# A change to a kernel

A Trainium2 kernel in raw Bass. Each change is traced through the code before it is run; then its result is given, and at the end why.

## The inputs

From the reference program:

~~~python
D_MODEL = 1024
BATCH = 1
SEQ = 1024
DEPTH = 2
CTX_LEN = 256
GRID_W = 64
D_MIX = D_MODEL
N_GROUPS = 4
GROUP_W = D_MIX // N_GROUPS
HEAD_DIM = 64
GROUP_HEADS = GROUP_W // HEAD_DIM
NORM_EPS = 1e-6
CONV_W = GROUP_W
MLA_HEADS = GROUP_HEADS
MLA_NOPE = HEAD_DIM
MLA_ROPE = HEAD_DIM // 2
MLA_QK = MLA_NOPE + MLA_ROPE
MLA_V = HEAD_DIM
MLA_W = MLA_HEADS * MLA_V
KV_RANK = D_MODEL // 8
ROPE_BASE = 10000.0
Q_BLOCK = 128
RWKV_HEADS = GROUP_HEADS
RWKV_N = HEAD_DIM
RWKV_W = GROUP_W
DECAY_LORA = 64
ICLR_LORA = 64
GATE_LORA = 128
RWKV_GN_EPS = 64e-5
RET_HEADS = GROUP_HEADS
RET_DK = HEAD_DIM
RET_DV = HEAD_DIM
RET_W = GROUP_W
RET_CHUNK = 128
RET_THETA_BASE = 10000.0
N_EXP = 16
CAP_FACTOR = 2
EXP_FF = D_MODEL
COLS_CONV = 3 * CONV_W
COLS_MLA = MLA_HEADS * MLA_QK + KV_RANK + MLA_ROPE
COLS_RWKV = 3 * RWKV_W + DECAY_LORA + ICLR_LORA + GATE_LORA
COLS_RET = 4 * RET_W
IN_COLS = COLS_CONV + COLS_MLA + COLS_RWKV + COLS_RET
~~~

The reference program's inputs, by name, type and shape:

~~~text
x: float32 [1, 1024, 1024]
c: float32 [1, 1024]
ctx: float32 [1, 256, 1024]
c_ctx: float32 [1024]
w_ada: float32 [2, 1024, 6144]
b_ada: float32 [2, 6144]
g_norm1: float32 [2, 1024]
g_norm2: float32 [2, 1024]
w_in: float32 [2, 1024, 3360]
w_out: float32 [2, 1024, 1024]
conv_w: float32 [2, 3, 256]
g_out_conv: float32 [2, 256]
g_kv_norm: float32 [2, 128]
w_uk: float32 [2, 128, 256]
w_uv: float32 [2, 128, 256]
g_q_norm: float32 [2, 96]
g_k_norm: float32 [2, 96]
g_out_mla: float32 [2, 256]
rwkv_mu: float32 [2, 1024]
rwkv_w0: float32 [2, 2, 256]
rwkv_w2: float32 [2, 2, 64, 256]
rwkv_a0: float32 [2, 2, 256]
rwkv_a2: float32 [2, 2, 64, 256]
rwkv_g2: float32 [2, 128, 256]
rwkv_k_k: float32 [2, 256]
rwkv_k_a: float32 [2, 256]
rwkv_r_k: float32 [2, 256]
g_ln_x: float32 [2, 256]
g_ret_norm: float32 [2, 256]
w_router: float32 [2, 1024, 16]
b_router: float32 [2, 16]
w_gate: float32 [2, 16, 1024, 1024]
w_up: float32 [2, 16, 1024, 1024]
w_down: float32 [2, 16, 1024, 1024]
~~~

## The kernel

This version passes the check below. Parts that the changes do not touch are left out, as marked.

~~~python
from contextlib import ExitStack
import numpy as np
import concourse.bass as bass
from concourse import mybir
ALU = mybir.AluOpType
ACT = mybir.ActivationFunctionType
F32 = mybir.dt.float32
I32 = mybir.dt.int32
U32 = mybir.dt.uint32
AX_X = mybir.AxisListType.X
P = 128
D = 1024
KT = D // P
# ... lines 14 to 16 left out
NCT = CTX // P
# ... lines 18 to 21 left out
HD = 64
# ... lines 23 to 26 left out
NE, FF = 16, 1024
CAPX, CAPC = 2 * SEQ // NE, 2 * CTX // NE
# ... lines 29 to 40 left out
    def up(self, n=1):
        self.made += n
        return self.sem, n
    def at(self, k):
        return self.sem, self.base + k
# ... lines 46 to 69 left out
def constants():
# ... lines 71 to 74 left out
    after, from_ = i[:, None] % CH > j[None, :], i[:, None] % CH >= j[None, :]
# ... lines 76 to 93 left out
    sc = HD ** -0.5
# ... lines 95 to 141 left out
        self.nc, self.g, self.I, self.blocks, self.bank, self.ring = nc, g, I, blocks, bank, ring
# ... lines 143 to 145 left out
        self.rows = self.bias
        sg = g.sg
# ... lines 148 to 185 left out
def stage_project(nc, g, I, l, M, need_ctx):
    sg, ps, hT, yT = g.sg, g.ps, g.hT, g.yT
# ... lines 188 to 190 left out
    NG, RW = len(groups), 2
# ... lines 192 to 214 left out
    A_, B_, C_, D_ = range(4)
    P1, P2, P6, P5, P7, P4, P3 = range(1, 8)
    C11, C22, C21, C12 = range(1, 5)
    T1, T2, T3, T4 = range(1, 5)
    S1, S2, S3, S4 = range(1, 5)
    with ExitStack() as cx:
        sb = Bufs(nc, cx, f"p{l}")
        w = [first_weights(g), sb("w", [P, KT, 512])]
        S = sb("S", [P, 3, 4, SEQ // 2])
# ... lines 224 to 246 left out
        def product_at(u, p):
            return pm.at(7 * u + p)
        def joined_at(u, c):
            return wd_.at(4 * u + c)
# ... lines 251 to 254 left out
        with nc.Block() as block:
# ... lines 256 to 273 left out
            def _(pe):
# ... lines 275 to 293 left out
                def product(n, j, b, x, y, first, last):
                    cols = slice(j * P, (j + 1) * P)
# ... lines 296 to 351 left out
            def _(act):
# ... lines 353 to 372 left out
                def parts(n, u):
# ... lines 374 to 408 left out
            def _(dve):
                link = linker(dve, chain)
                def hidden_sum(i):
                    if i in (S2, S4):
                        dve.wait_ge(*sd.at(i - 1))
                    a, b, op = {S1: (token_half(hT, 0, 1), token_half(hT, 1, 1), ALU.add),
                                S2: (hsum(S1), token_half(hT, 0, 0), ALU.subtract),
                                S3: (token_half(hT, 0, 0), token_half(hT, 0, 1), ALU.subtract),
                                S4: (token_half(hT, 1, 0), hsum(S2), ALU.subtract)}[i]
                    nc.vector.tensor_tensor(hsum(i), a, b, op).then_inc(*sd.up())
# ... lines 419 to 440 left out
                def joined(n, j, c):
                    u = u_of[n, j]
                    dve.wait_ge(*product_at(u, {C11: P2, C22: P5, C21: P4, C12: P3}[c]))
                    dve.wait_ge(*tcd.at(3 * u + {C11: 1, C12: 2, C21: 3, C22: 3}[c]))
                    if groups[n][2] == "tok" and c == C11:
                        s = tok_slots(n) + 1 + j
                        if s >= 2:
                            dve.wait_ge(*st[s % 2].at(zo_dmas(s // 2)))
                    dst, wd = target(n, j, c)
                    b = {C11: B_, C22: D_, C21: C_, C12: D_}[c]
                    nc.vector.tensor_tensor(dst, tc[:, 1 if c == C12 else 0, 0:wd], ps[:, b, 0:wd],
                                            ALU.subtract if c == C21 else ALU.add).then_inc(*wd_.up())
                def conv(n):
                    i, part = divmod(n, 5)
# ... lines 455 to 504 left out
                for u, (n, j) in enumerate(units):
                    more = u == last_u[n] and n + 1 < NG
# ... lines 507 to 565 left out
def stage_project_mla(nc, g, I, l, S, need_ctx):
    sg, ps, hT = g.sg, g.ps, g.hT
# ... lines 568 to 571 left out
    with ExitStack() as cx:
# ... lines 573 to 594 left out
        first = l == 0
# ... lines 596 to 963 left out
def stage_mla_attend(nc, g, I, l, S, need_ctx):
    sg, ps, yT = g.sg, g.ps, g.yT
# ... lines 966 to 984 left out
    with ExitStack() as cx:
# ... lines 986 to 994 left out
        sc, mxd, ex, tg = sg("at_sc"), sg("at_mx"), sg("at_ex"), sg("at_st")
        te_a, te_d, pv, ote = sg("evac_a"), sg("evac_d"), sg("at_pv"), sg("at_ote")
        otr, od, ytr, ye = sg("at_otr"), sg("at_od"), sg("transposed"), sg("at_ye")
# ... lines 998 to 1002 left out
        with nc.Block() as block:
# ... lines 1004 to 1008 left out
            def _(pe):
                def scores(u, i):
                    t, h, _ = units[u]
                    parts = score_parts(u)
# ... lines 1013 to 1129 left out
def stage_retention(nc, g, I, l, R_rwkv, need_ctx):
    sg, ps, yT = g.sg, g.ps, g.yT
    t_first = 0 if need_ctx else NCT
    with ExitStack() as cx:
# ... lines 1134 to 1293 left out
        sg.settle(stage_over=False)
        sc, ptd, om, sqd, od, ytr, ye, sbd = (sg(n) for n in ("at_sc", "at_ex", "at_pv", "at_ote", "normed", "transposed", "evac_a", "rt_sb"))
# ... lines 1296 to 1423 left out
def stage_rwkv_prep(nc, g, I, l, R, p):
    sg, ps, M = g.sg, g.ps, R["M"]
# ... lines 1426 to 1448 left out
    with nc.Block() as block:
# ... lines 1450 to 1462 left out
        def _(pe):
# ... lines 1464 to 1505 left out
            for n in range(DB - 1):
                for d in range(2):
                    j, cols = step(d, n)
# ... lines 1509 to 1555 left out
        def _(dve):
# ... lines 1557 to 1603 left out
            for n in range(DB - 1):
                for d in range(2):
                    j, cols = step(d, n)
# ... lines 1607 to 1612 left out
                for d in range(2):
                    j, cols = step(d, n)
# ... lines 1615 to 1622 left out
def stage_rwkv_scan(nc, g, I, l, R, p, need_ctx):
    sg, ps, M, yT = g.sg, g.ps, R["M"], g.yT
    KR, BK, ET, TD, BT = R["KR"], R["BK"], R["ET"], R["TD"], R["BYTOK"]
    order = [list(range(NT)), [1, 0] + list(range(NT - 1, NCT - 1, -1))]
    chunks = [[0, 1], [1, 0]]
    DD = (0, 1)
    HALF = [slice(0, CH), slice(CH, P)]
    with ExitStack() as cx:
# ... lines 1631 to 1633 left out
        TS = [sb(f"TS{d}", [P, 2, 2, CH]) for d in DD]
# ... lines 1635 to 1639 left out
        S = [sb(f"S{d}", [P, 3, CH]) for d in DD]
# ... lines 1641 to 1647 left out
        umm, ue, smm, su, ye = sig("umm"), sig("ue"), sig("smm"), sig("su"), sig("ye")
# ... lines 1649 to 1656 left out
        def rows(d, s, a):
            return BT[0 if a == 3 else d][:, order[d][s], a]
        with nc.Block() as block:
# ... lines 1660 to 1767 left out
            def _(dve):
# ... lines 1769 to 1805 left out
                def level_t(d, s, v):
# ... lines 1807 to 1809 left out
                    T2 = TS[d][:, a:2].rearrange("p a u n -> p (a u n)")
# ... lines 1811 to 1890 left out
    sg, ps, M = g.sg, g.ps, R["M"]
# ... lines 1892 to 1975 left out
def stage_out(nc, g, I, l, need_ctx):
    sg, ps, yT, M = g.sg, g.ps, g.yT, g.M
    pairs = [(t, t + 1) for t in range(0 if need_ctx else NCT, NT, 2)]
    N = len(pairs)
    order = [t for a, b in pairs for t in (b, a)]
    A_, B_, C_, D_ = 0, 1, 2, 3
    P1, P2, P6, P5, P7, P4, P3 = range(1, 8)
    S1, S2, S3, S4 = range(4)
    C11, C22, C21, C12 = range(1, 5)
    with ExitStack() as cx:
        sb = Bufs(nc, cx, f"o{l}")
        rows = sb("rows", [P, 2, 3, D])
# ... lines 1988 to 1994 left out
        hT2 = sb("hT2", [P, KT, P])
# ... lines 1996 to 1999 left out
        part = sb("part", [P, 2, 512])
# ... lines 2001 to 2004 left out
        T1, T2, T4 = (ws[:, i] for i in range(3))
        T3 = B12
# ... lines 2007 to 2025 left out
        xd, sqd, hd, tr, te = sg("coef"), sg("sq_done"), sg("normed"), sg("transposed"), sg("evac_a")
        lm, lte, sm, lgd, exd, afd, at, ae = sg("ro_lm"), sg("ro_lte"), sg("ro_sm"), sg("ro_lg"), sg("ro_ex"), sg("ro_aff"), sg("ro_at"), sg("ro_ae")
        xs, hs = [sg(f"out_slot{i}") for i in range(2)], [sg(f"out_slot{2 + i}") for i in range(2)]
        def product_at(j, p):
            return pm.at(7 * j + p)
        def joined_at(j, c):
            return cd.at(4 * j + c)
        with nc.Block() as block:
            @block.sync
            def _(sp):
# ... lines 2036 to 2046 left out
                for j in range(N):
                    if j:
                        for m in (2 * j, 2 * j + 1):
                            sp.wait_ge(*xd.at(m - 1))
                            sp.dma_start(xi_[:, m % 2], g.x_rows(I, l, order[m])).then_inc(*x_in[m % 2].up(16))
# ... lines 2052 to 2060 left out
            def _(pool):
                def new_rows(m):
                    pool.wait_ge(*xd.at(m + 1))
                    pool.dma_start(g.sum_rows(l)[order[m] * P - tok0:order[m] * P - tok0 + P], xo[:, m % 2]).then_inc(*xs[m % 2].up(16))
# ... lines 2065 to 2067 left out
                def normed_rows(m):
                    pool.wait_ge(*hd.at(m + 1))
                    pool.dma_start(g.h2[order[m] * P - tok0:order[m] * P - tok0 + P], h2[:, m % 2]).then_inc(*hs[m % 2].up(16))
# ... lines 2071 to 2081 left out
            def _(pe):
# ... lines 2083 to 2086 left out
                def turned(m):
                    pe.wait_ge(*hd.at(m + 1))
# ... lines 2089 to 2106 left out
                for j in range(N + 1):
# ... lines 2108 to 2115 left out
                    if on:
                        if j:
                            pe.wait_ge(*joined_at(j - 1, C11))
# ... lines 2119 to 2123 left out
                    if on:
                        pe.wait_ge(*tcd.at(3 * j + 1))
                        pe.wait_ge(*xsd.at(4 * j + S2 + 1))
# ... lines 2127 to 2131 left out
                    if on:
                        if j:
                            pe.wait_ge(*joined_at(j - 1, C12))
# ... lines 2135 to 2141 left out
                    if on:
                        pe.wait_ge(*tcd.at(3 * j + 2))
                        pe.wait_ge(*xsd.at(4 * j + S3 + 1))
# ... lines 2145 to 2150 left out
                    if on:
                        if j:
                            pe.wait_ge(*joined_at(j - 1, C21))
# ... lines 2154 to 2158 left out
                    if on:
                        pe.wait_ge(*joined_at(j, C22))
                        pe.wait_ge(*xsd.at(4 * j + S4 + 1))
# ... lines 2162 to 2167 left out
            def _(dve):
                link = linker(dve, chain)
                def token_sums(j, some):
                    if j >= 2:
                        dve.wait_ge(*product_at(j - 2, P3))
                    a11, a12, a21, a22 = (rows_of(j, r, k) for r in range(2) for k in range(2))
# ... lines 2174 to 2179 left out
                def weight_sum(i):
# ... lines 2181 to 2184 left out
                    to, a, b = ((T1, B12, B11), (T2, B22, T1), (T3, B22, B12), (T4, T2, B21))[i]
                    nc.vector.tensor_tensor(to, a, b, ALU.subtract).then_inc(*td.up())
                def joined(j, c):
                    dve.wait_ge(*product_at(j, {C11: P2, C22: P5, C21: P4, C12: P3}[c]))
                    dve.wait_ge(*tcd.at(3 * j + {C11: 1, C22: 3, C21: 3, C12: 3}[c]))
                    if c in (C11, C22) and j:
                        s = 0 if c == C22 else 1
                        dve.wait_ge(*xs[s].at(16 * j))
                    slot, half = {C11: (1, 0), C12: (1, 1), C21: (0, 0), C22: (0, 1)}[c]
                    b = {C11: B_, C22: D_, C21: C_, C12: D_}[c]
                    nc.vector.tensor_tensor(xo[:, slot, 512 * half:512 * half + 512], part[:, 1 if c == C12 else 0], ps[:, b],
                                            ALU.subtract if c == C21 else ALU.add).then_inc(*cd.up())
                def rows_out(m):
                    s = 1 if order[m] < NCT else 0
                    dve.wait_ge(*joined_at(m // 2, C12 if m % 2 else C21))
# ... lines 2200 to 2211 left out
                def shifted(m):
                    s = 1 if order[m] < NCT else 0
                    nc.vector.tensor_tensor(h2[:, m % 2], h2[:, m % 2], rows[:, s, 1], ALU.add).then_inc(*hd.up())
                def softmax(m):
# ... lines 2216 to 2218 left out
                    nc.vector.tensor_scalar(lg[:], lg[:], st[:, m % 2, 2:3], None, ALU.subtract).then_inc(*lgd.up())
# ... lines 2220 to 2222 left out
                def affinities(m):
                    dve.wait_ge(*at.at(m + 1))
                    nc.vector.tensor_copy(affinity_rows(g, order[m]), ps[0:NE, 7, P:2 * P]).then_inc(*ae.up())
# ... lines 2226 to 2270 left out
            def _(act):
                def partial(j, p, i):
                    act.wait_ge(*product_at(j, p))
                    if p == P1 and j:
                        act.wait_ge(*joined_at(j - 1, C21))
                    if p == P6 and j:
                        act.wait_ge(*joined_at(j - 1, C12))
                    if p == P7:
                        act.wait_ge(*joined_at(j, C11))
                    nc.scalar.copy(part[:, i], ps[:, A_]).then_inc(*tcd.up())
# ... lines 2281 to 2285 left out
                def turned_copy(m):
                    act.wait_ge(*tr.at(m + 1))
                    nc.scalar.copy(hT2[:].rearrange("p k n -> p (k n)"), bank(ps, 4, D)).then_inc(*te.up())
                def router_copy(m):
                    act.wait_ge(*lm.at(m + 1))
                    nc.scalar.copy(lgT[:], ps[:, 4, 0:P]).then_inc(*lte.up())
# ... lines 2292 to 2294 left out
                for j in range(N + 1):
# ... lines 2296 to 2300 left out
                    if on:
                        partial(j, P1, 0)
                    if j:
                        turned_copy(b)
                    if on:
                        partial(j, P6, 1)
# ... lines 2307 to 2309 left out
                        turned_copy(a)
                    if on:
                        partial(j, P7, 0)
                    if j:
                        router_copy(a)
# ... lines 2315 to 2326 stand in the diff
def keep_busy(nc, g, n):
    for _ in range(n):
        nc.tensor.matmul(g.ps[:, 7, 0:3 * P], g.ident, g.tabs, start=True, stop=True)
def stage_topk(nc, g, I, l, need_ctx):
    sg, ps = g.sg, g.ps
    HALF = SEQ // 2
    NP = 64 + NE if need_ctx else 32 + NE
    A, B, C = slice(0, NE), slice(32, 32 + NE), slice(64, 64 + NE)
# ... lines 2335 to 2400 left out
        sg.settle()
def stage_moe(nc, g, I, l, need_ctx):
    sg, ps = g.sg, g.ps
    RW, w = MOE_RW, g.moe_w
    A_, B_, C_, D_, CB, CD, YB = 0, 1, 2, 3, 4, 5, 6
# ... lines 2406 to 2411 stand in the diff
        xe = sb("xe", [P, 2, D])
        xT = sb("xT", [P, 2, KT, P])
        xs = sb("xs", [P, 4, 4, HF])
        t2 = sb("t2", [P, 2, 4, 512])
        part = sb("part", [P, 2, 512])
        cb = sb("cb", [P, 2, 2, 512])
        hid = sb("hid", [P, FF])
        hT2 = sb("hT2", [P, KT, P])
        ye = sb("ye", [P, D])
        rows = sb("rows", [P, D])
        small = sg("small_in")
        w_in = [sg(f"w_slot{i}") for i in range(RW)]
        ga, sc = [sg(f"moe_gather{b}") for b in range(2)], sg("moe_scatter")
        pm, td, xsd, tcd, cd = sg("moe_pm"), sg("moe_wsum"), sg("moe_xsum"), sg("moe_part"), sg("moe_join")
        xtr, xte, hs, hd, htr, he, dm, yd = (sg(n) for n in ("moe_xtr", "moe_xte", "moe_silu", "moe_hid", "moe_htr", "moe_hte", "moe_dm", "moe_ye"))
        chain, achain, tf = sg("dve_chain"), sg("moe_achain"), sg("moe_tfirst")
        if need_ctx:
            xc = sb("xc", [CAPC, D])
            xTc = sb("xTc", [P, KT, CAPC])
            gu = sb("gu", [P, 512])
            hTc = sb("hTc", [P, 4, 2, CAPC])
            yc = sb("yc", [P, 256])
            rowc = sb("rowc", [P, 256])
# ... lines 2435 to 2445 stand in the diff
        def joined_at(e, c):
            return cd.at(4 * e + c)
        def tokens(e, k, r):
# ... lines 2449 to 2454 stand in the diff
                sp.dma_start(rows[:], row(g.mod[l, 0, 5 * D:6 * D])).then_inc(*small.up(16))
                if need_ctx:
# ... lines 2457 to 2467 stand in the diff
                        sp.wait_ge(*product_at(eo, {"11": P5, "12": P7, "21": P4, "22": P3}[name[1:]]))
                    load_expert_part(sp, g, I, l, j)
            @block.gpsimd
            def _(pool):
                def gather(e):
# ... lines 2473 to 2487 left out
                for e in range(NE):
# ... lines 2489 to 2492 left out
                    pool.wait_ge(*yd.at(e + 1))
                    if e:
                        pool.wait_ge(*sc.at(16 * e))
                    pool.indirect_dma_start(dst, bass.IndirectOffsetOnAxis(ap=g.tok[:, 0, e:e + 1], axis=0), ye[:], None,
                                            compute_op=ALU.add).then_inc(*sc.up(16))
                    if need_ctx:
                        pool.wait_ge(*ydc.at(e + 1))
                        if e:
                            pool.wait_ge(*scc.at(16 * e))
                        pool.indirect_dma_start(dst.rearrange("t (q f) -> (t q) f", q=4), bass.IndirectOffsetOnAxis(ap=g.tok4[:, e:e + 1], axis=0),
                                                yc[:], None, compute_op=ALU.add).then_inc(*scc.up(16))
                pool.wait_ge(*sc.at(16 * NE))
                if need_ctx:
                    pool.wait_ge(*scc.at(16 * NE))
            @block.tensor
            def _(pe):
                def x_transposes(e, half):
                    if half == 0:
# ... lines 2511 to 2516 stand in the diff
                        ins = nc.tensor.transpose(ps[:, C_, k * P:(k + 1) * P], xe[:, e % 2, (4 * half + k) * P:(4 * half + k + 1) * P], g.ident)
                    ins.then_inc(*xtr.up())
                def c_transposes(e):
                    pe.wait_ge(*gac.at(16 * (e + 1)))
                    if e:
                        pe.wait_ge(*xtec.at(e))
                    if e >= 2:
                        pe.wait_ge(*ydc.at(e - 1))
                    for k in range(KT):
                        ins = nc.tensor.transpose(ps[:, CD, 256 + k * CAPC:256 + (k + 1) * CAPC], xc[:, k * P:(k + 1) * P], g.ident[0:CAPC, 0:CAPC])
                    ins.then_inc(*xtrc.up())
                def product(b, x, weights, first):
                    for k in range(4):
                        for q in range(2):
                            ins = nc.tensor.matmul(ps[HF * q:HF * q + HF, b, :], x[:, k], weights[q][:, k], start=(first and k == 0), stop=(k == 3),
                                                   skip_group_check=True)
# ... lines 2533 to 2539 left out
                def first_products(e):
                    pe.wait_ge(*xte.at(2 * e + 1))
                    if e:
                        pe.wait_ge(*tcd.at(3 * e))
                    product(A_, tokens(e, 0, 0), raw(e, "11"), True)
                    pe.wait_ge(*xte.at(2 * e + 2))
                    if e:
                        pe.wait_ge(*joined_at(e - 1, C11))
                    product(B_, tokens(e, 1, 0), raw(e, "21"), True)
                def context_products(e):
                    pe.wait_ge(*xtec.at(e + 1))
                    if e:
                        pe.wait_ge(*chd.at(e))
                    for half in range(2):
                        parts = [raw(e, f"{half + 1}1"), raw(e, f"{half + 1}2")]
                        for k in range(4):
                            for q in range(4):
                                ins = nc.tensor.matmul(ps[32 * q:32 * q + 32, CB, :], xTc[:, 4 * half + k], parts[q % 2][q // 2][:, k],
                                                       start=(half == 0 and k == 0), stop=(half == 1 and k == 3))
                    ins.then_inc(*cgu.up())
                def context_turned(e):
                    pe.wait_ge(*cev.at(e + 1))
                    for i in range(4):
                        ins = nc.tensor.transpose(ps[:, CB, i * P:(i + 1) * P], gu[:, i * P:(i + 1) * P], g.ident)
                    ins.then_inc(*ctr.up())
                def hidden_turned(e, half):
                    pe.wait_ge(*hd.at(2 * e + 1 + half))
                    for k in range(4):
                        ins = nc.tensor.transpose(ps[:, C_ + half, k * P:(k + 1) * P], hid[:, (4 * half + k) * P:(4 * half + k + 1) * P], g.ident)
                    ins.then_inc(*htr.up())
                def other_products(e):
                    more = e + 1 < NE
                    pe.wait_ge(*tcd.at(3 * e + 1))
                    pe.wait_ge(*xsd.at(4 * e + S2 + 1))
                    pe.wait_ge(*td.at(8 * e + 4 if e else 2))
                    product(A_, xs[:, S2], [t2[:, 0], t2[:, 1]], False)
# ... lines 2576 to 2581 stand in the diff
                        if need_ctx:
                            c_transposes(e + 1)
                    pe.wait_ge(*tcd.at(3 * e + 2))
                    pe.wait_ge(*xsd.at(4 * e + S3 + 1))
                    pe.wait_ge(*td.at(8 * e + 6))
                    product(A_, xs[:, S3], summed(e, "12"), False)
                    if more:
                        pe.wait_ge(*xte.at(2 * e + 4))
                    pe.wait_ge(*td.at(8 * e + 8))
                    product(C_, tokens(e, 1, 1), summed(e, "21"), True)
                    pe.wait_ge(*joined_at(e, C22))
                    pe.wait_ge(*xsd.at(4 * e + S4 + 1))
                    product(D_, xs[:, S4], summed(e, "22"), False)
                keep_busy(nc, g, 10)
                x_transposes(0, 0)
                x_transposes(0, 1)
                if need_ctx:
                    c_transposes(0)
                first_products(0)
# ... lines 2601 to 2612 stand in the diff
                    if e:
                        pe.wait_ge(*yd.at(e))
                    for half in range(2):
                        if half and e + 1 == NE:
                            hidden_turned(e, 1)
                        pe.wait_ge(*he.at(2 * e + half + 1))
                        for c in range(2):
                            name = f"d{2 * half + c}"
                            quarter_in(pe, name, e)
                            for k in range(4):
# ... lines 2623 to 2641 stand in the diff
                def x_copy(e, half):
                    act.wait_ge(*xtr.at(2 * e + half + 1))
                    nc.scalar.copy(xT[:, e % 2, 4 * half:4 * half + 4].rearrange("p k n -> p (k n)"), ps[:, C_]).then_inc(*xte.up())
                def c_copy(e):
                    act.wait_ge(*xtrc.at(e + 1))
                    nc.scalar.copy(xTc[:].rearrange("p k n -> p (k n)"), ps[:, CD, 256:256 + KT * CAPC]).then_inc(*xtec.up())
                def partial(e, p, i):
                    act.wait_ge(*product_at(e, p))
                    if p == P1 and e:
# ... lines 2651 to 2659 stand in the diff
                    return nc.scalar.activation(hid[HF * r:HF * r + HF, 512 * n:512 * n + 512], out_of(c)[0:HF], ACT.Silu)
                def context_copy(e):
                    act.wait_ge(*cgu.at(e + 1))
                    nc.scalar.copy(gu[:], ps[:, CB]).then_inc(*cev.up())
                def context_gate(e):
                    act.wait_ge(*ctr.at(e + 1))
                    if e:
                        act.wait_ge(*dmc.at(e))
                    nc.scalar.activation(hTc[:], ps[:, CB].rearrange("p (i q n) -> p i q n", i=4, q=4)[:, :, 0:2], ACT.Silu).then_inc(*cgs.up())
# ... lines 2669 to 2672 left out
                partial(0, P1, 0)
                if need_ctx:
                    context_copy(0)
                    context_gate(0)
                for e in range(NE):
                    more = e + 1 < NE
                    partial(e, P6, 1)
                    if more:
# ... lines 2681 to 2683 left out
                            c_copy(e + 1)
                    partial(e, P7, 0)
                    gate(e, C11)
                    link(gate(e, C22))
                    link(gate(e, C21))
                    nc.scalar.copy(out_of(C21)[0:HF], out_of(C11)[HF:P]).then_inc(*hs.up())
# ... lines 2690 to 2703 stand in the diff
                    dve.wait_ge(*xte.at(2 * e + 2))
                    if e:
                        dve.wait_ge(*product_at(e - 1, P3))
                    for i, (a, b, op) in enumerate(((tokens(e, 0, 1), tokens(e, 1, 1), ALU.add),
                                                    (xs[:, S1], tokens(e, 0, 0), ALU.subtract),
                                                    (tokens(e, 0, 0), tokens(e, 0, 1), ALU.subtract),
                                                    (tokens(e, 1, 0), xs[:, S2], ALU.subtract))):
                        if i in (S2, S4):
                            dve.wait_ge(*xsd.at(4 * e + i))
                        nc.vector.tensor_tensor(xs[:, i], a, b, op).then_inc(*xsd.up())
                def first_t2():
                    for q, m in enumerate("gu"):
                        quarter_in(dve, m + "11", 0)
                        quarter_in(dve, m + "12", 0)
                        nc.vector.tensor_tensor(t2[:, q], quarter(m + "12", 0), quarter(m + "11", 0), ALU.subtract).then_inc(*tf.up())
                    for q, m in enumerate("gu"):
# ... lines 2720 to 2731 stand in the diff
                        if i == 1:
                            quarter_in(dve, m + "22", e)
                        if i in (1, 3):
                            dve.wait_ge(*td.at(8 * e + 2 * (i - 1 if i == 1 else 1) + q + 1))
                        if i == 3:
                            dve.wait_ge(*td.at(8 * e + 3 + q))
                        if i == 2 and e == 0:
                            dve.wait_ge(*td.at(3 + q))
                        to, a, b = ((b11, b12, b11), (t2[:, q], b22, b11), (b12, b22, b12), (b21, t2[:, q], b21))[i]
                        nc.vector.tensor_tensor(to, a, b, ALU.subtract).then_inc(*td.up())
                def joined(e, c):
                    dve.wait_ge(*product_at(e, {C11: P2, C22: P5, C21: P4, C12: P3}[c]))
                    dve.wait_ge(*tcd.at(3 * e + {C11: 1, C12: 2, C21: 3, C22: 3}[c]))
                    b = {C11: B_, C22: D_, C21: C_, C12: D_}[c]
                    nc.vector.tensor_tensor(out_of(c), part[:, 1 if c == C12 else 0], ps[:, b],
                                            ALU.subtract if c == C21 else ALU.add).then_inc(*cd.up())
# ... lines 2748 to 2758 stand in the diff
                    weight_sums(0, i)
                if need_ctx:
                    context_hidden(0)
                joined(0, C11)
                dve.wait_ge(*small.at(80 if need_ctx else 16))
                for e in range(NE):
                    more = e + 1 < NE
                    joined(e, C22)
                    joined(e, C21)
                    hidden(e, 0)
                    joined(e, C12)
# ... lines 2770 to 2775 stand in the diff
                    if e:
                        dve.wait_ge(*sc.at(16 * e))
# ... lines 2778 to 2792 stand in the diff
    pass
def build(nc, I, C, out, dbg=None):
    g = Core()
    g.nc = nc
    kind = "Internal"
    def dram(name, shape):
        if dbg is not None and name in dbg:
# ... lines 2800 to 2815 left out
        g.sg = Signals(ctx, nc)
        fixed = Bufs(nc, ctx, "all")
        g.ps = ctx.enter_context(nc.psum_tensor("ps", [P, 8, 512], F32))
# ... lines 2819 to 2823 left out
        g.gate = fixed("gate", [P, 2, NE])
        g.tok4 = fixed("tok4", [P, NE], I32)
        g.gate4 = fixed("gate4", [P, NE])
# ... lines 2827 to 2893 left out
    arrays, I, C = {}, {}, {}
# ... lines 2895 to 2897 left out
        I[name] = nc.dram_tensor(f"in_{name}_dram", a.shape, _mybir.dt.from_np(a.dtype), kind="ExternalInput").ap()
# ... lines 2899 to 2905 left out
~~~

## The check

Each version is built for the chip and then run in the instruction-level simulator with its race detector on. The run must end, and the outputs must be finite and agree with the reference within bounds. A version can fail by a data race, a semaphore race, a deadlock, NaN or inf, wrong values, a read of memory that it has not written, or a refusal by the build. The simulator fills memory that was never written with NaN and refuses most reads of bytes that still belong to an earlier tile.

## Change 1, to the kernel above

~~~diff
--- before.py
+++ after.py
@@ -2315,12 +2315,14 @@
                         exponentials(a)
         sg.settle()
 MOE_RW = 16
-MOE_ORDER = [("g11", 0), ("u11", 0), ("g21", 0), ("u21", 0), ("g12", 0), ("u12", 0), ("g22", 0), ("u22", 0),
-             ("d0", -1), ("d1", -1), ("d2", -1), ("d3", -1)]
-MOE_PARTS = [(name, e + d) for e in range(NE + 1) for name, d in MOE_ORDER if 0 <= e + d < NE]
-PART_AT = {part: j for j, part in enumerate(MOE_PARTS)}
+MOE_ORDER = [[("g11", 0), ("u11", 0), ("g12", 0), ("u12", 0), ("g21", 0), ("u21", 0), ("g22", 0), ("u22", 0),
+              ("d0", 0), ("d1", 0), ("d2", 0), ("d3", 0)],
+             [("g11", 0), ("u11", 0), ("g21", 0), ("u21", 0), ("g12", 0), ("u12", 0), ("g22", 0), ("u22", 0),
+              ("d0", -1), ("d1", -1), ("d2", -1), ("d3", -1)]]
+MOE_PARTS = [[(name, e + d) for e in range(NE + 1) for name, d in order if 0 <= e + d < NE] for order in MOE_ORDER]
+PART_AT = [{part: j for j, part in enumerate(parts)} for parts in MOE_PARTS]
 def load_expert_part(sp, g, I, l, j):
-    name, e = MOE_PARTS[j]
+    name, e = MOE_PARTS[l][j]
     half, c = divmod(int(name[1]), 2) if name[0] == "d" else (int(name[1]) - 1, int(name[2]) - 1)
     src = I[{"g": "w_gate", "u": "w_up", "d": "w_down"}[name[0]]][l, e].rearrange("(k p) f -> p k f", p=P)
     sp.dma_start(g.moe_w[:, j % MOE_RW], src[:, 4 * half:4 * half + 4, 512 * c:512 * c + 512]).then_inc(*g.sg(f"w_slot{j % MOE_RW}").up(16))
@@ -2406,6 +2408,8 @@
     P1, P2, P6, P5, P7, P4, P3 = range(1, 8)
     S1, S2, S3, S4 = range(4)
     C11, C22, C21, C12 = range(1, 5)
+    D1, D2, D6, D7, D5, D4, D3 = range(1, 8)
+    T3, T2, T1, T4 = range(1, 5)
     HF = P // 2
     with ExitStack() as cx:
         sb = Bufs(nc, cx, f"e{l}")
@@ -2435,11 +2439,12 @@
             gac, scc = sg("moe_cgather0"), sg("moe_cscatter")
             cgu, cev, ctr, cgs, chd, dmc, ydc = (sg(n) for n in ("moe_cgu", "moe_cev", "moe_ctr", "moe_cgs", "moe_chd", "moe_cdm", "moe_cye"))
             xtrc, xtec = sg("moe_cxtr"), sg("moe_cxte")
+            dpm, dtd, dxs, dpc, dcd = (sg(n) for n in ("moe_dpm", "moe_dwsum", "moe_dxsum", "moe_dpart", "moe_djoin"))
         dst = g.sum_rows(l)
         def quarter(name, e):
-            return w[:, PART_AT[name, e] % RW]
+            return w[:, PART_AT[l][name, e] % RW]
         def quarter_in(eng, name, e):
-            j = PART_AT[name, e]
+            j = PART_AT[l][name, e]
             eng.wait_ge(*w_in[j % RW].at(16 * (j // RW)))
         def product_at(e, p):
             return pm.at(7 * e + p)
@@ -2449,6 +2454,23 @@
             return xT[:, e % 2, 4 * k:4 * k + 4, r * HF:(r + 1) * HF]
         def out_of(c):
             return cb[:, {C11: 0, C12: 0, C21: 1, C22: 1}[c], {C11: 0, C21: 0, C12: 1, C22: 1}[c]]
+        def down_at(e, p):
+            return dpm.at(7 * e + p)
+        def down_sum_at(e, t):
+            return dtd.at(4 * e + t)
+        def down_joined_at(e, c):
+            return dcd.at(4 * e + c)
+        def hidden_rows(k, r):
+            return hT2[:, 4 * k:4 * k + 4, r * HF:(r + 1) * HF]
+        def hidden_sum(i):
+            return hid[:, 4 * HF * i:4 * HF * i + 4 * HF].rearrange("p (k n) -> p k n", n=HF)
+        def down_part(i):
+            return part[:, 1, 256 * i:256 * i + 256]
+        def down_out(c):
+            k, r = {C11: (0, 1), C22: (0, 0), C21: (1, 0), C12: (1, 1)}[c]
+            return hidden_rows(k, r)
+        DA, DB_, DC, DD = YB, YB + 1, C_, D_
+        down_t2 = cb[:].rearrange("p a b n -> p (a b) n")
         with nc.Block() as block:
             @block.sync
             def _(sp):
@@ -2457,11 +2479,11 @@
                     for q in range(4):
                         sp.dma_start(rowc[32 * q:32 * q + 32], g.mod[l, 1, 5 * D + 256 * q:5 * D + 256 * q + 256].partition_broadcast(32)) \
                             .then_inc(*small.up(16))
-                for j in range(RW, len(MOE_PARTS)):
-                    name, eo = MOE_PARTS[j - RW]
+                for j in range(RW, len(MOE_PARTS[l])):
+                    name, eo = MOE_PARTS[l][j - RW]
                     if name[0] == "d":
                         if need_ctx:
-                            sp.wait_ge(*dmc.at(eo + 1))
+                            sp.wait_ge(*down_at(eo, {"d0": D5, "d1": D7, "d2": D4, "d3": D3}[name]))
                         else:
                             sp.wait_ge(*dm.at(4 * eo + int(name[1]) + 1))
                     else:
@@ -2511,6 +2533,8 @@
                         pe.wait_ge(*ga[e % 2].at(16 * (e // 2 + 1)))
                         if e >= 2:
                             pe.wait_ge(*he.at(2 * (e - 2) + 1))
+                            if need_ctx:
+                                pe.wait_ge(*down_joined_at(e - 2, C21))
                     else:
                         pe.wait_ge(*xte.at(2 * e + 1))
                     for k in range(4):
@@ -2576,6 +2600,8 @@
                     if more:
                         x_transposes(e + 1, 0)
                     pe.wait_ge(*(he.at(2 * e) if e else td.at(4)))
+                    if need_ctx and e:
+                        pe.wait_ge(*down_joined_at(e - 1, C12))
                     product(D_, xs[:, S1], summed(e, "11"), True)
                     if more:
                         x_transposes(e + 1, 1)
@@ -2601,12 +2627,61 @@
                 if need_ctx:
                     context_products(0)
                     context_turned(0)
+                def context_down(e):
+                    pe.wait_ge(*chd.at(e + 1))
+                    if e:
+                        pe.wait_ge(*ydc.at(e))
+                    for m in range(4):
+                        quarter_in(pe, f"d{m}", e)
+                    for half in range(2):
+                        for i in range(4):
+                            for q in range(4):
+                                ins = nc.tensor.matmul(ps[32 * q:32 * q + 32, CD, 0:256], hTc[:, i, half],
+                                                       quarter(f"d{2 * half + q // 2}", e)[:, i, 256 * (q % 2):256 * (q % 2) + 256],
+                                                       start=(half == 0 and i == 0), stop=(half == 1 and i == 3))
+                    ins.then_inc(*dmc.up())
+                def down_product(b, x, weights, first):
+                    for k in range(4):
+                        for q in range(2):
+                            ins = nc.tensor.matmul(ps[HF * q:HF * q + HF, b, 0:256], x[:, k], weights[:, k, 256 * q:256 * q + 256],
+                                                   start=(first and k == 0), stop=(k == 3), skip_group_check=True)
+                    ins.then_inc(*dpm.up())
+                def down_products(e):
+                    if e:
+                        pe.wait_ge(*yd.at(e))
+                    pe.wait_ge(*he.at(2 * e + 1))
+                    down_product(DA, hidden_rows(0, 0), quarter("d0", e), True)
+                    pe.wait_ge(*he.at(2 * e + 2))
+                    down_product(DB_, hidden_rows(1, 0), quarter("d2", e), True)
+                    pe.wait_ge(*dpc.at(3 * e + 1))
+                    pe.wait_ge(*dxs.at(4 * e + S2 + 1))
+                    pe.wait_ge(*down_sum_at(e, T2))
+                    down_product(DA, hidden_sum(S2), down_t2, False)
+                    if e + 1 < NE:
+                        context_turned(e + 1)
+                    pe.wait_ge(*dpc.at(3 * e + 2))
+                    pe.wait_ge(*dxs.at(4 * e + S3 + 1))
+                    down_product(DA, hidden_sum(S3), quarter("d1", e), False)
+                    pe.wait_ge(*down_sum_at(e, T1))
+                    down_product(DD, hidden_sum(S1), quarter("d0", e), True)
+                    pe.wait_ge(*down_sum_at(e, T4))
+                    down_product(DC, hidden_rows(1, 1), quarter("d2", e), True)
+                    pe.wait_ge(*down_joined_at(e, C22))
+                    pe.wait_ge(*dxs.at(4 * e + S4 + 1))
+                    down_product(DD, hidden_sum(S4), quarter("d3", e), False)
                 for e in range(NE):
                     other_products(e)
+                    if need_ctx:
+                        context_down(e)
+                        if e + 1 < NE:
+                            context_products(e + 1)
+                            first_products(e + 1)
+                        hidden_turned(e, 0)
+                        hidden_turned(e, 1)
+                        down_products(e)
+                        continue
                     if e + 1 < NE:
                         first_products(e + 1)
-                        if need_ctx:
-                            context_products(e + 1)
                     hidden_turned(e, 0)
                     if e + 1 < NE:
                         hidden_turned(e, 1)
@@ -2623,19 +2698,6 @@
                                 ins = nc.tensor.matmul(ps[:, YB + c, :], hT2[:, 4 * half + k], quarter(name, e)[:, k],
                                                        start=(half == 0 and k == 0), stop=(half == 1 and k == 3))
                             ins.then_inc(*dm.up())
-                    if need_ctx:
-                        pe.wait_ge(*chd.at(e + 1))
-                        if e:
-                            pe.wait_ge(*ydc.at(e))
-                        for half in range(2):
-                            for i in range(4):
-                                for q in range(4):
-                                    ins = nc.tensor.matmul(ps[32 * q:32 * q + 32, CD, 0:256], hTc[:, i, half],
-                                                           quarter(f"d{2 * half + q // 2}", e)[:, i, 256 * (q % 2):256 * (q % 2) + 256],
-                                                           start=(half == 0 and i == 0), stop=(half == 1 and i == 3))
-                        ins.then_inc(*dmc.up())
-                        if e + 1 < NE:
-                            context_turned(e + 1)
             @block.scalar
             def _(act):
                 link = linker(act, achain)
@@ -2651,9 +2713,18 @@
                         act.wait_ge(*joined_at(e - 1, C21))
                     if p == P6 and e:
                         act.wait_ge(*joined_at(e - 1, C12))
+                        if need_ctx:
+                            act.wait_ge(*down_joined_at(e - 1, C12))
                     if p == P7:
                         act.wait_ge(*joined_at(e, C11))
                     nc.scalar.copy(part[:, i], ps[:, A_]).then_inc(*tcd.up())
+                def down_partial(e, p, i):
+                    act.wait_ge(*down_at(e, p))
+                    if p == D1:
+                        act.wait_ge(*joined_at(e, C12))
+                    if p == D7:
+                        act.wait_ge(*down_joined_at(e, C11))
+                    nc.scalar.copy(down_part(i), ps[:, DA, 0:256]).then_inc(*dpc.up())
                 def gate(e, c):
                     act.wait_ge(*joined_at(e, c))
                     r, n = (0, 0) if c == C11 else (0, 1) if c == C12 else (1, 0) if c == C21 else (1, 1)
@@ -2690,14 +2761,20 @@
                     gate(e, C12)
                     nc.scalar.copy(out_of(C22)[0:HF], out_of(C12)[HF:P]).then_inc(*hs.up())
                     if more:
-                        partial(e + 1, P1, 0)
                         if need_ctx:
                             context_copy(e + 1)
+                        partial(e + 1, P1, 0)
                     for half in range(2):
                         act.wait_ge(*htr.at(2 * e + half + 1))
+                        if need_ctx and e:
+                            act.wait_ge(*yd.at(e))
                         nc.scalar.copy(hT2[:, 4 * half:4 * half + 4].rearrange("p k n -> p (k n)"), ps[:, C_ + half]).then_inc(*he.up())
-                    if more and need_ctx:
-                        context_gate(e + 1)
+                    if need_ctx:
+                        down_partial(e, D1, 0)
+                        down_partial(e, D6, 1)
+                        if more:
+                            context_gate(e + 1)
+                        down_partial(e, D7, 0)
             @block.vector
             def _(dve):
                 def token_sums(e):
@@ -2720,12 +2797,15 @@
                         quarter_in(dve, m + "22", 0)
                         dve.wait_ge(*tf.at(q + 1))
                         nc.vector.tensor_tensor(t2[:, q], quarter(m + "22", 0), t2[:, q], ALU.subtract).then_inc(*td.up())
-                def weight_sums(e, i):
+                def weight_sums(e, i, halves=(0, 1)):
                     if i == 0:
-                        dve.wait_ge(*product_at(e, P2))
+                        dve.wait_ge(*product_at(e, P1))
                         if need_ctx:
                             dve.wait_ge(*cgu.at(e + 1))
-                    for q, m in enumerate("gu"):
+                    if i == 3:
+                        dve.wait_ge(*product_at(e, P2))
+                    for q in halves:
+                        m = "gu"[q]
                         b11, b12, b21, b22 = (quarter(m + n, e) for n in ("11", "12", "21", "22"))
                         if i == 0:
                             quarter_in(dve, m + "12", e)
@@ -2748,11 +2828,67 @@
                 def hidden(e, n):
                     dve.wait_ge(*hs.at(2 * e + n + 1))
                     h = slice(512 * n, 512 * n + 512)
-                    nc.vector.tensor_tensor(hid[:, h], hid[:, h], cb[:, 1, n], ALU.mult).then_inc(*hd.up())
+                    if need_ctx:
+                        nc.vector.scalar_tensor_tensor(hid[:, h], hid[:, h], g.gate[:, 0, e:e + 1], cb[:, 1, n], ALU.mult, ALU.mult).then_inc(*hd.up())
+                    else:
+                        nc.vector.tensor_tensor(hid[:, h], hid[:, h], cb[:, 1, n], ALU.mult).then_inc(*hd.up())
                 def context_hidden(e):
                     dve.wait_ge(*cgs.at(e + 1))
                     nc.vector.tensor_tensor(hTc[:], hTc[:], ps[:, CB].rearrange("p (i q n) -> p i q n", i=4, q=4)[:, :, 2:4], ALU.mult) \
                         .then_inc(*chd.up())
+                def context_rows(e):
+                    dve.wait_ge(*dmc.at(e + 1))
+                    if e:
+                        dve.wait_ge(*scc.at(16 * e))
+                    nc.vector.scalar_tensor_tensor(yc[:], ps[:, CD, 0:256], g.gate4[:, e:e + 1], rowc[:], ALU.mult, ALU.mult) \
+                        .then_inc(*ydc.up())
+                def down_weight_sum(e, t):
+                    d11, d12, d21, d22 = (quarter(f"d{m}", e) for m in range(4))
+                    if t == T3:
+                        quarter_in(dve, "d1", e)
+                        quarter_in(dve, "d3", e)
+                        dve.wait_ge(*dmc.at(e + 1))
+                    if t == T2:
+                        quarter_in(dve, "d0", e)
+                        dve.wait_ge(*down_sum_at(e, T3))
+                    if t == T1:
+                        dve.wait_ge(*down_at(e, D1))
+                        dve.wait_ge(*down_sum_at(e, T2))
+                    if t == T4:
+                        quarter_in(dve, "d2", e)
+                        dve.wait_ge(*down_at(e, D2))
+                        dve.wait_ge(*down_sum_at(e, T2))
+                    to, a, b, op = {T3: (d12, d22, d12, ALU.subtract), T2: (down_t2, d12, d11, ALU.add),
+                                    T1: (d11, d22, down_t2, ALU.subtract), T4: (d21, down_t2, d21, ALU.subtract)}[t]
+                    nc.vector.tensor_tensor(to, a, b, op).then_inc(*dtd.up())
+                def hidden_sums(e):
+                    dve.wait_ge(*he.at(2 * e + 2))
+                    a11, a12, a21, a22 = (hidden_rows(k, r) for r in range(2) for k in range(2))
+                    for i, (a, b, op) in enumerate(((a21, a22, ALU.add), (hidden_sum(S1), a11, ALU.subtract), (a11, a21, ALU.subtract),
+                                                    (a12, hidden_sum(S2), ALU.subtract))):
+                        if i in (S2, S4):
+                            dve.wait_ge(*dxs.at(4 * e + i))
+                        nc.vector.tensor_tensor(hidden_sum(i), a, b, op).then_inc(*dxs.up())
+                def down_joined(e, c):
+                    dve.wait_ge(*down_at(e, {C11: D2, C22: D5, C21: D4, C12: D3}[c]))
+                    dve.wait_ge(*dpc.at(3 * e + {C11: 1, C12: 2, C21: 3, C22: 3}[c]))
+                    dve.wait_ge(*dxs.at(4 * e + S4 + 1))
+                    b = {C11: DB_, C22: DD, C21: DC, C12: DD}[c]
+                    flat = lambda v: v.rearrange("p (k n) -> p k n", n=HF)
+                    nc.vector.tensor_tensor(down_out(c), flat(down_part(1 if c == C12 else 0)), flat(ps[:, b, 0:256]),
+                                            ALU.subtract if c == C21 else ALU.add).then_inc(*dcd.up())
+                def down_rows(e):
+                    dve.wait_ge(*down_joined_at(e, C12))
+                    if e:
+                        dve.wait_ge(*sc.at(16 * e))
+                    for c in (C11, C22, C21, C12):
+                        r, n = {C11: (0, 0), C12: (0, 1), C21: (1, 0), C22: (1, 1)}[c]
+                        for q in range(2):
+                            cols = slice(512 * n + 256 * q, 512 * n + 256 * q + 256)
+                            at = slice(HF * q, HF * q + HF)
+                            ins = nc.vector.tensor_tensor(ye[HF * r:HF * r + HF, cols].rearrange("p (k n) -> p k n", n=HF), down_out(c)[at],
+                                                          rows[at, cols].rearrange("p (k n) -> p k n", n=HF), ALU.mult)
+                    ins.then_inc(*yd.up())
                 first_t2()
                 token_sums(0)
                 for i in (0, 2, 3):
@@ -2770,6 +2906,31 @@
                     hidden(e, 1)
                     if more:
                         token_sums(e + 1)
+                    if need_ctx:
+                        down_weight_sum(e, T3)
+                        down_weight_sum(e, T2)
+                        context_rows(e)
+                        if more:
+                            weight_sums(e + 1, 0)
+                        hidden_sums(e)
+                        down_weight_sum(e, T1)
+                        down_weight_sum(e, T4)
+                        down_joined(e, C11)
+                        if more:
+                            weight_sums(e + 1, 1, (0,))
+                        down_joined(e, C22)
+                        if more:
+                            weight_sums(e + 1, 1, (1,))
+                        down_joined(e, C21)
+                        down_joined(e, C12)
+                        if more:
+                            weight_sums(e + 1, 2)
+                            weight_sums(e + 1, 3)
+                            context_hidden(e + 1)
+                            joined(e + 1, C11)
+                        down_rows(e)
+                        continue
+                    if more:
                         for i in range(3):
                             weight_sums(e + 1, i)
                     dve.wait_ge(*dm.at(4 * e + 4))
@@ -2778,15 +2939,6 @@
                     nc.vector.scalar_tensor_tensor(ye[:], bank(ps, YB, D), g.gate[:, 0, e:e + 1], rows[:], ALU.mult, ALU.mult).then_inc(*yd.up())
                     if more:
                         weight_sums(e + 1, 3)
-                    if need_ctx:
-                        dve.wait_ge(*dmc.at(e + 1))
-                        if e:
-                            dve.wait_ge(*scc.at(16 * e))
-                        nc.vector.scalar_tensor_tensor(yc[:], ps[:, CD, 0:256], g.gate4[:, e:e + 1], rowc[:], ALU.mult, ALU.mult) \
-                            .then_inc(*ydc.up())
-                        if more:
-                            context_hidden(e + 1)
-                    if more:
                         joined(e + 1, C11)
         sg.settle()
 class Core:
~~~

### Trace

1. The hunks, in order.
- MOE_ORDER, MOE_PARTS, PART_AT become per layer: index 0 puts d0..d3 with their own expert and 12 before 21; index 1 keeps the old order. `load_expert_part` indexes `[l]`.
- stage_moe gains D1.. and T3.. numbers, five semaphores (dpm, dtd, dxs, dpc, dcd), and views on hT2, hid, part[:,1], cb. Banks: DA=6, DB_=7, DC=2, DD=3.
- sp: d slots are freed on down products when need_ctx.
- PE: extra waits in x_transposes and before P5; context_down moves early; a seven-product down projection is added; context_products goes before first_products; context_turned moves after D6.
- ACT: down_partial, a yd wait before the hT2 copy, context_gate between D6 and D7.
- DVE: gate folded into hidden, weight_sums waits P1 (P2 only for i=3), new down functions, reordered loop.

2. Is the algebra right? d0..d3 are b11,b12,b21,b22. T3: d12=b22-b12. T2: cb=T3+b11. T1: d11=b22-T2=b12-b11. T4: d21=T2-b21. Sums: S1=a21+a22, S2=S1-a11, S3=a11-a21, S4=a12-S2. Bank 6 holds a11·b11, then +S2·T2, then +S3·T3. Bank 3 holds S1·T1, then +S4·b22; bank 2 holds a22·T4. C11=P1+P2, C22=U3+P5, C21=U3-P4, C12=U2+P5+P3. This is the Winograd form. The gate moves from ye to hid on the same token partition, and the down product is linear in it.

3. Do the semaphore numbers follow issue order? dpm issue order is D1,D2,D6,D7,D5,D4,D3, matching `range(1, 8)`. dtd: T3,T2,T1,T4 = 1..4. dpc: D1,D6,D7 = 1..3; C12 takes `down_part(1)` after 2, C21 and C22 take part 0 after 3. dcd: C11,C22,C21,C12. With `weight_sums(e + 1, 1, (0,))` and then `(1,)`, td is still 8e+3, 8e+4 for its expert. All agree.

4. Weight slots, layer 0. e0 is j=0..11 and e1 is j=12..23, so 16 preloads end at e1's u12. j=16..19 (e1 g21..u22) wait P5 and P7 of e0; j=20..23 (e1 d0..d3) wait P4 and P3 of e0; j=24..27 wait D5,D7,D4,D3 of e0; j=28..31 wait P5,P7 of e1. PE in trip 1 runs other_products(1) before context_products(2), which needs up to j=31, and D3 of e0 came in trip 0, so no cycle arises. The last j=191 waits for j=175, u22 of e14: P3. Freed too soon? d0 is last read by D5, d1 by D7 (T2's read precedes D6), d2 by D4, d3 by D3; context_down is behind `dve.wait_ge(*dmc.at(e + 1))` in T3.

5. Raw g/u overwritten early? `weight_sums` i=0 writes b11 after P1, and in layer 0 after cgu(e+1), so after all context reads. i=3 writes b21 after P2. b12 is read as a raw operand only by context_products. In layer 1 i=1 and i=2 touch t2 and b12 only; t2's former reader P6(e) has finished by the joins of e.

6. Removed ordering: context_down(e) used to run after context_products(e+1), hence after `xtec`. Now it writes bank 5 right after other_products(e), while ACT's c_copy(e+1) reads bank 5. Can they meet? ACT issues c_copy(e+1) before `partial(e, P7, 0)`; joined(e,C22) waits tcd 3e+3; PE waits `joined_at(e, C22)` before P3, ahead of context_down. ACT is strict FIFO per the Trainium skill's PSUM page, so the copy is finished. The other reader of bank 5, context_rows(e-1), is covered by `pe.wait_ge(*ydc.at(e))`. c_transposes(e+1) waits ydc(e) from its own lines.

7. Banks 2 and 3. hidden_turned(e,0)/(1) write them after hd, which follows the joins that read them. D5 and D4 follow `he.at(2 * e + 2)`. x_transposes(e+2) into bank 2 waits `down_joined_at(e, C21)`. P5 of e+1 into bank 3 waits he 2e+2 and `down_joined_at(e, C12)`. D3 waits down_joined C22. Banks 6 and 7: D1(e) waits yd(e), after all joins of e-1; D6 waits dpc 1, D7 waits dpc 2. `start` clears per bank and quadrant, and the two 64-partition halves own different quadrants, so no group clears another.

8. Reused SBUF. cb: T2 writes it after hidden(e,1) and after T3's semaphore; ACT's last cb copy preceded hs 2e+2. joined(e+1,C11) rewrites cb after down_joined C12, which waited D3, so D6 and T1/T4 reads are done. hid: hidden_sums writes after he 2e+2, so both transposes are done; gate(e+1,C11) waits joined(e+1,C11), issued after D3. part[:,1]: `act.wait_ge(*joined_at(e, C12))` before D1's copy; D7's copy waits C11; P6 of e+1 waits down_joined(e,C12).

9. hT2 receives results: C11 goes onto a21, which only hidden_sums reads (dxs wait); C22 onto a11, read by D1; C21 onto a12, read by D2; C12 onto a22, read by D4, and it waits D3. The next hT2 copy waits yd(e+1). No live operand is lost.

10. Deadlock walk, trip 0. PE: other_products, context_down(0), context_products(1), first_products(1), hidden_turned, D1, D2, then D6 needing dpc 1, dxs, T2. ACT: context_copy(1), P1 copy of e1, two he copies, D1 copy, D6 copy. DVE: T3 and T2 (dmc 1), context_rows, weight_sums(1,0) (P1, cgu both issued), hidden_sums, T1, T4, C11. PE then runs context_turned(1) and D7 after dpc 2; ACT context_gate(1), then D7's copy after C11; DVE C22 needs D5 and dpc 3, both reachable; PE D3 after C22; then context_hidden(1), joined(1,C11), down_rows. Trip 1 adds waits on yd(1), ydc(1), and sc/scc 16, all from trip 0. The trip with e=15 drops the `more` parts consistently. The pool's gather lines are left out, but other_products(e) gained no need for a later gather.

11. Legality. down_rows reads hT2 and rows from partition 64q, the same quadrant, and writes ye at 64r; only inputs of differing quadrants are warned of. Does one `yd` cover all eight writes? They are one strict-FIFO queue and the increment sits on the last. down_joined has one PSUM input. The down products' matmul outputs start at 0 or 64 with 256 fp32 columns in one bank. No tile grows. Five semaphores are added to this stage; the total cannot be formed from the printed lines.

12. No fault survived. The riskiest new access is context_down's early write to bank 5 against c_copy, closed by `pe.wait_ge(*joined_at(e, C22))` through tcd. The likely forecast is a pass; residual risk lies in the unseen preload and gather lines and the semaphore total.

Verdict before the run: it passes the check (chance of passing: 82 in 100).

### Result

The version passed the check.

## Why change 1 passed

A near version failed with a data race:

~~~text
PsumBankConflict: PSUM bank conflict (core 0): Activation READ(ps) and the earlier PE WRITE(ps) both use PSUM bank 6, partitions 0-31, and nothing orders them: the earlier instruction is PE instruction #5907 and engine Activation is only synchronized with PE instructions through #5900.
Prior Instruction I-14949 :  PE Matmult out=[dt.float32@ps_set+3328:[[4096, 64], [1, 256]]] in=[dt.float32@moe_w0_set+22016:[[32768, 128], [1, 256]], dt.float32@e0_hT2_set+896:[[1024, 128], [1, 64]]] start_tensor_calc=False stop_tensor_calc=True tile_size=(128, 64) tile_position=(0, 0) 
[cut]
~~~

From that version to this one (the hunks that bear on the fault; one other is left out):

~~~diff
--- before.py
+++ after.py
@@ -2470,5 +2470,5 @@
             k, r = {C11: (0, 1), C22: (0, 0), C21: (1, 0), C12: (1, 1)}[c]
             return hidden_rows(k, r)
-        DA, DB_, DC, DD = ((YB + i // 2, slice(256 * (i % 2), 256 * (i % 2) + 256)) for i in range(4))
+        DA, DB_, DC, DD = YB, YB + 1, C_, D_
         down_t2 = cb[:].rearrange("p a b n -> p (a b) n")
         with nc.Block() as block:
@@ -2534,4 +2534,6 @@
                         if e >= 2:
                             pe.wait_ge(*he.at(2 * (e - 2) + 1))
+                            if need_ctx:
+                                pe.wait_ge(*down_joined_at(e - 2, C21))
                     else:
                         pe.wait_ge(*xte.at(2 * e + 1))
@@ -2599,4 +2601,6 @@
                         x_transposes(e + 1, 0)
                     pe.wait_ge(*(he.at(2 * e) if e else td.at(4)))
+                    if need_ctx and e:
+                        pe.wait_ge(*down_joined_at(e - 1, C12))
                     product(D_, xs[:, S1], summed(e, "11"), True)
                     if more:
@@ -2637,9 +2641,8 @@
                                                        start=(half == 0 and i == 0), stop=(half == 1 and i == 3))
                     ins.then_inc(*dmc.up())
-                def down_product(at, x, weights, first):
-                    b, cols = at
+                def down_product(b, x, weights, first):
                     for k in range(4):
                         for q in range(2):
-                            ins = nc.tensor.matmul(ps[HF * q:HF * q + HF, b, cols], x[:, k], weights[:, k, 256 * q:256 * q + 256],
+                            ins = nc.tensor.matmul(ps[HF * q:HF * q + HF, b, 0:256], x[:, k], weights[:, k, 256 * q:256 * q + 256],
                                                    start=(first and k == 0), stop=(k == 3), skip_group_check=True)
                     ins.then_inc(*dpm.up())
@@ -2722,5 +2725,5 @@
                     if p == D7:
                         act.wait_ge(*down_joined_at(e, C11))
-                    nc.scalar.copy(down_part(i), ps[:, DA[0], DA[1]]).then_inc(*dpc.up())
+                    nc.scalar.copy(down_part(i), ps[:, DA, 0:256]).then_inc(*dpc.up())
                 def gate(e, c):
                     act.wait_ge(*joined_at(e, c))
~~~

The easiest place to break was `down_partial(e, D1, 0)`. Its waits are `down_at(e, p)` and `joined_at(e, C12)`, and the second is a DVE join that precedes the down products; then ACT reads bank 6. PE meanwhile goes straight on to D2, whose only new wait is `he.at(2 * e + 2)`, so nothing orders D2 against that copy. The version holds because `DA, DB_, DC, DD = YB, YB + 1, C_, D_` puts D2 in bank 7.

The near version packed two 256-column outputs into a bank. Its message names a PE write at `ps_set+3328`: 3328 = 6·512 + 256, the near version's DB_. The operand `moe_w0_set+22016` is slot 10, which holds `d2` for experts 0, 4, 8 and 12, at k = 3, q = 0, which is the seventh of D2's eight matmuls. PE #5907 lies seven past the synchronized #5900, so #5900 is D1's last. The ACT read, cut from the message, must be D1's copy: in the printed code only `down_partial` reads bank 6 on ACT, and the copies of D6 and D7 wait for products issued after D2. Disjoint columns did not help: the message counts by bank and partitions, as does the Trainium skill's PSUM page, which says any two engines on one bank and quadrant collide.

D6 and D7 return to bank 6 only after `dpc` 3e+1 and 3e+2. Moving DC and DD to banks 2 and 3 needed the two added waits, `down_joined_at(e - 2, C21)` and `down_joined_at(e - 1, C12)`. Omitting those waits was not run.

The trace in hindsight. The forecast was right. Step 7 decided it: with the outputs in banks 6, 7, 2 and 3, as step 1 lists them, it closed each return to a bank with its wait. It never asked the near version's question, whether D2 may write while ACT copies D1; the separate bank 7 answers that only implicitly. Step 12 instead ranked `context_down` on bank 5 as riskiest, a sound but different place. Step 4 rests on left-out preload lines, and step 10 on left-out gather lines. The pass settles, for the simulator, the preloads, the gathers and the semaphore total left open in step 11; it settles nothing about the chip.

To carry over. When a chain of products is split over PSUM regions and another engine copies one partial while TensorE runs on, check that the next unordered product lies in another bank or quadrant, not merely other columns, and that each bank borrowed for this has a wait before its old owner writes it again.
